# A change to a kernel

A Trainium2 kernel in raw Bass. Each change is traced through the code before it is run; then its result is given, and at the end why.

## The inputs

From the reference program:

~~~python
D_MODEL = 1024
BATCH = 1
SEQ = 256
DEPTH = 1
POOL_WINDOWS = (2, 4, 8, 16)
POOL_GROUPS = len(POOL_WINDOWS)
POOL_GROUP_DIM = D_MODEL // 16
POOL_WIDTH = POOL_GROUPS * POOL_GROUP_DIM
ATTN_PATTERNS = ((128, 1), (512, 4), (2048, 16))
N_ATTN_GROUPS = len(ATTN_PATTERNS)
HEAD_DIM = 64
HEADS_PER_GROUP = 4
N_ATTN_HEADS = N_ATTN_GROUPS * HEADS_PER_GROUP
ATTN_WIDTH = N_ATTN_HEADS * HEAD_DIM
ATTN_OUT_WIDTH = HEADS_PER_GROUP * HEAD_DIM
ROPE_THETA = 10000.0
BLOCK = 128
N_BRANCHES = 2
IN_WIDTH = POOL_WIDTH + 3 * ATTN_WIDTH + N_BRANCHES * D_MODEL
D_FF = ((8 * D_MODEL // 3 + 255) // 256) * 256
N_MOD = 9
EPS = 1e-6
DEPTH_2 = 2
GRID_W = 64
CTX_LEN = 256
N_MIXERS = 2
D_FF_2 = 2816
GMLP_D_FF = 6 * D_MODEL
GMLP_HALF = GMLP_D_FF // 2
CHUNK = 128
GMLP_GROUPS = 8
HEAD_DIM_2 = 128
N_HEADS = D_MODEL // HEAD_DIM_2
N_KV_HEADS = 2
Q_DIM = N_HEADS * HEAD_DIM_2
KV_DIM = N_KV_HEADS * HEAD_DIM_2
Q_BLOCK = 128
LN_EPS = 1e-5
RMS_EPS = 1e-6
N_B = DEPTH_2 // 2
def setup_inputs(seed=0):
    out = dict(first_inputs(seed))
    for name, value in second_inputs(seed + 1).items():
        if name != "x":
            out[name + "_2"] = value
    return out
def setup_inputs(seed=0):
    import zlib
    import numpy as np
    out = dict(_drawn_inputs(seed))
    spreads = {}
    factors = {'b_ada': 3.361,
     'g_norm_ffn1': 6.599,
     'g_norm_mix': 6.662,
     'pool_scale': 3.71,
     'g_norm_ffn2': 7.457,
     'ctx_2': 4.598,
     'b_mod_2': 3.425,
     'gmlp_ln_g_2': 8.0,
     'gmlp_ln_b_2': 8.0,
     'gmlp_b_s_2': 8.0,
     'attn_q_norm_2': 8.0,
     'attn_k_norm_2': 8.0}
    for name, (base, spread) in spreads.items():
        noise = np.random.default_rng([zlib.crc32(name.encode()), seed]).standard_normal(out[name].shape)
        drawn = base * np.exp(spread * noise) if base else spread * noise
        out[name] = __import__('jax').numpy.asarray(drawn.astype(out[name].dtype))
    for name, factor in factors.items():
        out[name] = (out[name] * factor).astype(out[name].dtype)
    return out
~~~

## The kernel

This version passes the check below. Parts that the changes do not touch are left out, as marked.

~~~python
import math
from contextlib import ExitStack
from dataclasses import dataclass
import numpy as np
import concourse.bass as bass
from concourse import mybir
F32 = mybir.dt.float32
F32R = mybir.dt.float32r
I32 = mybir.dt.int32
ALU = mybir.AluOpType
ACT = mybir.ActivationFunctionType
AX = mybir.AxisListType
P = 128
D = 1024
KT = D // P
S = 256
FT = 22
FS = 4
CT = 24
ALPHA = 4.0 ** 0.25
NEG = -1.0e30
SLABS = [[0, 1]] + [list(range(i, i + FS)) for i in range(2, FT, FS)]
ALONE = 3
PAIRS = [[i, i + 1] for i in range(0, SLABS[ALONE][0], 2)]
CSLABS = [list(range(i, i + FS)) for i in range(0, CT, FS)]
LAT, CTX, BOTH = (0, S), (S, 2 * S), (0, 2 * S)
INV2PI = float(np.float32(1.0 / (2.0 * math.pi)))
MAGIC = 12582912.0
PI_PARTS = (6.28125, float(np.float32(2.0 * math.pi - 6.28125)),
            2.0 * math.pi - 6.28125 - float(np.float32(2.0 * math.pi - 6.28125)))
LIM = 3.1415925
VECS = {}
# ... lines 33 to 38 left out
NV = _n
RING = 4
LEAD = 3
BEHIND = 2
EARLY = 6
def halves(r):
    return range(r[0] // S, r[1] // S)
def half_of(h):
    return (h * S, h * S + S)
def slots_of(slabs, base=0, width=FS):
    return {f: base + (n % 2) * width + i for n, slab in enumerate(slabs) for i, f in enumerate(slab)}
SECTIONS = ([(0, n, 0) for n in (1, 0, 2, 4, 3)] + [(1, n, 1) for n in (1, 0, 2)]
            + [(0, n, 0) for n in (5, 6, 7, 8)] + [(1, n, 0) for n in (1, 0, 2)]
            + [(1, n, 2) for n in range(3, 9)] + [(2, n, 2) for n in range(5)] + [(2, n, 0) for n in range(5, 9)])
EARLIER = 21
def section(group, sec, whose):
    if group == 0:
        return ("ma", sec, [(0, 0)], "ba")
    both = [(1, 2 * group - 1), (2, 2 * group)]
    return (f"mm{group - 1}", sec, both[whose:whose + 1] if whose < 2 else both, f"bm{group - 1}")
PIECES = [section(*o) for o in SECTIONS]
def piece_of(which, sec):
    group, half = (which + 1) // 2, (which + 1) % 2 if which else 0
    return min(i for i, o in enumerate(SECTIONS) if o == (group, sec, half) or o == (group, sec, 2))
def mod_tile(m):
    if m < 32:
        return m % 4 // 2, m % 2, m // 4
    return m // 16, m % 16 // 8, m % 8
def mod_number(p, half, j):
    return 4 * j + 2 * p + half if p < 2 else 16 * p + 8 * half + j
def mod_key(which, sec, j=7):
    p = piece_of(which, sec)
    return (mod_number(p, 1, j if p < 2 else 7), [w for _, w in PIECES[p][2]].index(which))
def mod_slot(m):
    return m % 16 if m < 32 else 16 + m % 4
U_FROM = {"w1": ("n1", None), "wpqk": ("nm", None), "wv": ("nm", None), "wg": ("nm", None), "w2": ("n2", None),
# ... lines 75 to 99 left out
class Plan:
    def __init__(self, total):
        self.total = total
        self.stream, self.order = [], []
        self.split = self.fetched = 0
        self.used = {}
        self.uses, self.held, self.turn = [0] * 8, {7}, 0
# ... lines 107 to 109 left out
        self.rate = self.credit = 0.0
        self.norming = False
        self.filler = []
        self.pairs = 0
        self.lows = set()
        self.h_free = {}
        self.squares = 0
        self.tallies = {}
        self.nth_tally = 0
        self.coefs = {}
        self.scaled = set()
        self.last = None
    def put(self, what, **fields):
        w = Work(what, len(self.order), **fields)
        self.order.append(w)
        return w
    def bank(self, hold=False):
        while self.turn % 8 in self.held:
            self.turn += 1
        b = self.turn % 8
        self.turn += 1
        self.uses[b] += 1
        if hold:
            self.held.add(b)
        return (b, self.uses[b])
    def two_banks(self):
        while self.turn % 2 or self.turn % 8 in self.held or (self.turn + 1) % 8 in self.held:
            self.turn += 1
        return (self.bank(), self.bank())
    def fetch(self):
        if self.fetched < self.total:
            self.put("fetch", n=self.fetched)
            self.fetched += 1
    def split_next(self):
        n = self.split
        self.split += 1
        while self.fetched <= n:
            self.fetch()
        self.put("split", n=n)
        self.fetch()
    def chunk(self, name, i, lead=LEAD):
        n = len(self.stream)
        self.stream.append((name, i))
        while self.split <= min(n + lead, self.total - 1):
            self.split_next()
        self.background()
        for f in self.late.pop(n, []):
            f()
        return n
    def later(self, k, f):
        self.late.setdefault(len(self.stream) - 1 + k, []).append(f)
    def flush(self):
        while self.late:
            for f in self.late.pop(min(self.late)):
                f()
    def mod_fetch(self, done):
        m = self.mod_loads
        fresh = m < 16 or 32 <= m < 36
        if m >= self.mod_limit or not (fresh or (m - 16 if m < 32 else m - 4) < done):
            return False
        self.put("modload", n=m)
        self.mod_loads += 1
        return True
    def mod_step(self):
        m = self.mods
        if m >= self.mod_limit:
            return
        self.mods += 1
        while self.mod_loads <= m:
            assert self.mod_fetch(m)
        self.put("mod", n=m)
        while self.mod_fetch(m + 1) and self.mod_loads < m + 18:
            pass
    def mod_until(self, which, sec):
        while self.mods < 16 * max(piece_of(which, sec) + 1, 2):
            self.mod_step()
    def background(self):
        self.credit += self.rate
        for _ in range(0 if self.norming else 2):
            p = self.mods // 16
            cost = (1.0, 1.6)[len(PIECES[p][2]) - 1] if p < len(PIECES) else 1.0
            if self.credit < cost:
                return
            self.credit -= cost
            self.mod_step()
    def column(self, key, kind, which=0, sec=0):
        if kind != "scaled":
            self.mod_until(which, sec)
        at = len(self.coefs)
        self.coefs[key] = at
        self.put("coef", st=kind, at=at, q=which, f=sec, after=key)
        return key
    def fill(self, n=1):
        for _ in range(n):
            while self.filler and next(self.filler[0], "done") == "done":
                self.filler.pop(0)
    def drain(self, g):
        for _ in g:
            pass
    def tally(self, r, centred, before):
        self.nth_tally += 1
        t = dict(n=self.nth_tally, r=r, centred=centred, bank=self.bank(True), todo=[], first=True, before=before)
        self.tallies[r] = t
        return t
    def square(self, t, k):
        self.put("square", n=t["n"], k=k, r=t["r"], j=self.squares, after=t["before"](k))
        t["todo"].append((k, self.squares))
        self.squares += 1
        if len(t["todo"]) > BEHIND:
            self.sums(t)
    def sums(self, t):
        k, j = t["todo"].pop(0)
        self.put("sums", n=t["n"], k=k, r=t["r"], j=j, bank=t["bank"], centred=t["centred"], first=t["first"],
                 final=k == KT - 1)
        t["first"] = False
    def tallied(self, r, eps, fills):
        self.norming = True
        t = self.tallies.pop(r)
        self.fill(min(fills[0], 1))
        while t["todo"]:
            self.sums(t)
        self.put("stat", n=t["n"], r=r, bank=t["bank"], centred=t["centred"], eps=eps)
        self.fill(min(fills[0] - 1, 1))
        self.put("root", n=t["n"], r=r, bank=t["bank"], centred=t["centred"])
        b = t["bank"][0]
        self.held.discard(b)
        if self.turn % 8 == b:
            self.turn += 1
        self.fill(fills[0] - 2)
        return t
    def norm_tiles(self, what, site, t, r, fills, after, **fields):
        for k in range(KT + 1):
            self.put(what, st=site, k=k, n=t["n"], r=r, after=after, **fields)
            if k < KT:
                self.fill(fills[1])
        self.norming = False
    def rms(self, site, which, sec, gain, fills, after, ahead=0):
        if not ahead:
            t = self.tallied(LAT, 1e-6, fills)
        self.column((site, "c"), gain, which, sec + 1)
        for _ in range(ahead):
            self.split_next()
        if ahead:
            t = self.tallied(LAT, 1e-6, fills)
        self.mod_until(which, sec)
        self.norm_tiles("rms", site, t, LAT, fills, after, q=which, f=sec)
    def layer_norm(self, site, l, i, ll, sec, r, keep, fills, after):
        t = self.tallied(r, 1e-5, fills)
        li = 3 * l + i
        w = 1 + 2 * ll + r[0] // S
        self.mod_until(w, sec + 1)
        self.mod_until(w, sec)
        self.column((site, "c"), f"lg{li}", w, sec + 1)
        self.column((site, "b"), f"lb{li}", w, sec + 1)
        self.column((site, "s"), "shift", w, sec)
        self.norm_tiles("ln", site, t, r, fills, after, q=w, f=sec, slab=li)
        if not keep:
            return
        if li not in self.scaled:
            self.scaled.add(li)
            self.column(("ca", li), "scaled", f"lg{li}")
            self.column(("cb", li), "scaled", f"lb{li}")
        for k in range(KT):
            self.later(1 + k // 3, lambda k=k: self.put("rescale", st=site, k=k, r=r, slab=li))
    def project(self, name, i, st, what, r, **fields):
        n = self.chunk(name, i)
        w = self.put(what, st=st, n=n, r=r, bank=self.bank(), **fields)
        self.used[n] = (w.id, 0)
        return w
    def ffn_in(self, st, f, q, r):
        j = self.pairs
        self.pairs += 1
        self.project(st + "i", f, st, "gate", r, f=f, j=j)
        yield
        self.project(st + "i", FT + f, st, "up", r, f=f, j=j)
        self.hidden(st, f, q, j, r)
    def hidden(self, st, f, q, j, r):
        after = tuple(self.h_free[q, h] for h in halves(r) if (q, h) in self.h_free)
        def high():
            self.put("hhi", st=st, f=f, q=q, j=j, r=r, after=after)
            def low():
                self.put("hlo", st=st, f=f, q=q, j=j, r=r)
                self.lows |= {(st, f, h) for h in halves(r)}
            self.later(1, low)
        self.later(1, high)
    def hidden_by_now(self, st, slab, r):
        while any((st, f, h) not in self.lows for f in slab for h in halves(r)):
            for f in self.late.pop(min(self.late)):
                f()
    def out_tile(self, st, n, slab, at, qs, mm, r, c, norm, final):
        per = 8 // len(slab)
        w = self.put("out", st=st, n=c, slab=at, fs=tuple(slab), qs=tuple(qs), k=mm, at=(mm % per) * len(slab), r=r,
                     bank=self.bank())
        if norm is not None and final:
            for h in halves(r):
                q = half_of(h)
                if q not in self.tallies:
                    self.tally(q, norm, lambda k, st=st, at=at, h=h: ("acc", (st, at, k, h)))
                self.square(self.tallies[q], mm)
        return w
    def outer(self, st, w_out, first, slab, at, qs, r, norm=None):
        per = 8 // len(slab)
        for mm in range(KT):
# ... lines 313 to 319 left out
        for q in qs:
            for h in halves(r):
                self.h_free[q, h] = (w.id, 0)
    def outer_halves(self, st, w_out, first, slab, at, qs, norm):
        per, n0 = 8 // len(slab), len(self.stream)
        def half(r):
            for mm in range(KT):
                c = mm // per
# ... lines 328 to 339 left out
        self.filler.append(half(LAT))
    def ffn(self, st, w_out, r, gates, norm, slabs=SLABS, base=0, width=FS, early=0, alone=0, at=0):
        firsts = [sum(len(x) for x in slabs[:n]) for n in range(len(slabs))]
        slots = slots_of(slabs, base, width)
        made = []
        def out(n, norm=None):
            if not made:
                made.append(1)
                for g in gates:
                    self.column(*g)
            return self.outer(st, w_out, firsts[n], slabs[n], n + at, [slots[f] for f in slabs[n]],
                              LAT if n < alone else r, norm)
        for n, slab in enumerate(slabs):
            for f in slab:
                if f >= early:
                    yield from self.ffn_in(st, f, slots[f], LAT if n < alone else r)
                    yield
            if n:
                yield from out(n - 1)
            if 0 < n == alone - 1:
                self.rate = 4.0
        n = len(slabs) - 1
        if r is BOTH:
            self.outer_halves(st, w_out, firsts[n], slabs[n], n + at, [slots[f] for f in slabs[n]], norm)
        else:
            yield from out(n, norm)
    def wide(self, name, st, blk, per, tts, what):
        banks = tuple(self.bank(True) for _ in tts)
        for part in range(KT // per):
            c = self.chunk(name, blk * (KT // per) + part)
            w = self.put(what, st=st, n=c, k=part, f=blk, fs=tuple(tts), banks=banks, final=part == KT // per - 1)
            self.used[c] = (w.id, tts[-1])
            if w.final:
                for b in banks:
                    self.held.discard(b[0])
                if what == "gelu_v":
                    self.later(1, lambda: [self.put("v_stats", f=blk, k=tt) for tt in tts])
            yield
    def through(self, st, name, norm):
        for mm in range(KT):
            w = self.project(name, mm, st, "merge", LAT, k=mm)
            if LAT not in self.tallies:
                self.tally(LAT, norm, lambda k: ("acc", (st, 0, k, 0)))
            self.square(self.tallies[LAT], mm)
        for q in range(2 * FS):
            self.h_free[q, 0] = (w.id, 0)
        return w
def first_stage(p):
    tiles = [(what, f) for f in SLABS[0] for what in ("gate", "up")]
    for what, f in tiles:
        p.stream.append(("w1i", f if what == "gate" else FT + f))
    at = len(p.coefs)
    banks = tuple(p.bank() for _ in tiles)
    def coefs(a, b):
        p.coefs["n1", "c", b - 1] = at
        p.put("coef", st="g1", at=at, f=1, k=a, n=b, after=("n1", "c", b - 1))
    def norm(k, part):
        p.put("rms", st="n1", k=k, n=t["n"], r=LAT, at=part, gates=(("n1", "c", max(k, 3)),))
    def products(k):
        p.put("by_feature", st="w1", k=k, r=LAT, banks=banks)
    for _ in range(16):
        p.mod_step()
    t = p.tallied(LAT, 1e-6, (0, 0))
    coefs(0, 4)
    for k in range(4):
        norm(k, 0)
    norm(4, 2)
    for _ in tiles:
        p.split_next()
    for k in range(4):
        products(k)
    for _ in range(4):
        p.mod_step()
    for k in range(4, KT):
        coefs(k, k + 1)
        norm(k, 1)
        if k < KT - 1:
            p.mod_step()
        norm(k + 1, 2)
        products(k)
        if k < KT - 1:
            for _ in range(3):
                p.mod_step()
    p.norming = False
    for i, (what, f) in enumerate(tiles):
        p.split_next()
        j = p.pairs
        p.put(what, st="w1i", n=i, r=LAT, bank=banks[i], f=f, j=j, after=("first", i))
        p.used[i] = ("first", i)
        if what == "up":
            p.pairs += 1
            p.hidden("w1", f, slots_of(SLABS)[f], j, LAT)
def product_key(w):
    return w.after or (w.id, 0)
def schedule(total):
# ... lines 435 to 442 left out
    for _ in range(RING):
        p.fetch()
    p.put("cond", q=0, n=0)
    t = p.tally(LAT, False, lambda k: None)
    for k in range(KT):
        p.square(t, k)
    first_stage(p)
    for who in (1, 2):
        p.put("condload", q=who, n=who)
        p.put("cond", q=who, n=who)
    p.rate = 1.4
    main = p.ffn("w1", "w1o", LAT, [(("w1", 0), "half", 0, 2)], False, early=2)
    p.put("ctxload")
    for _ in range(8):
        next(main)
    p.rate = 0.72
    p.put("maskload")
    for i in range(14):
# ... lines 461 to 464 left out
    w1_last = (p.order[p.h_free[7, 0][0]].id, 0)
    def context():
        p.column(("nc", "c"), "one", 2, 1)
        p.mod_until(2, 0)
        for k in range(KT):
            p.put("ctxu", st="nc", k=k, r=CTX)
            p.later(4 + k // 2, lambda k=k: p.put("ctxscale", k=k))
            if k % 2:
                yield
        yield from p.ffn("f0", "f0p", CTX, [(("f0", 1), "half", 2, 2)], None, PAIRS, 4, 2)
    p.rate = 1.6
    p.rms("nm", 0, 3, "gm", (0, 0), w1_last)
    p.put("padding")
    for t_ in range(2):
        p.project("wpqk", t_, "wpqk", "pool_in", LAT, k=t_)
    for step in range(4):
        p.put("pool_sum", k=step)
    pending, pooling = [], [0, 1, 2, 3]
    def rope_one():
        i = pending.pop(0)
        p.put("rope1", k=i, bank=p.bank())
    for t_ in range(12):
        p.project("wpqk", 2 + t_, "wpqk", "qk1", LAT, k=t_)
        if pending:
            rope_one()
        elif pooling:
# ... lines 491 to 497 left out
        for _ in p.wide("wv", "wv", blk, 4, (0, 1), "v1"):
# ... lines 499 to 501 left out
    p.rate = 0.9
    p.fill(1)
    for t_ in range(2):
        p.put("pool_map", k=t_, bank=p.bank())
    n1 = 8
# ... lines 507 to 516 left out
    p.rate = 1.6
# ... lines 518 to 520 left out
        nm_last = (w.id, 0)
# ... lines 522 to 524 left out
        p.used[c] = (w.id, 1)
    for q in range(4):
        p.h_free[q, 1] = (w.id, 1)
    p.column(("wo", 0), "whole", 0, 5)
    p.fill(1)
    p.through("wo", "wo", False)
    p.rms("n2", 0, 6, "g2", (3, 1), nm_last)
    p.rate = 1.1
    p.drain(p.ffn("w2", "w2o", LAT, [(("w2", 0), "half", 0, 8)], False))
    p.flush()
    w2_last = p.h_free[7, 0]
    p.put("spatialload")
    t = p.tallied(LAT, 1e-6, (2, 1))
    p.column(("nf", "c"), "gf", 1, 1)
    p.mod_until(1, 0)
    p.column("ca_gf", "scaled", "gf")
    p.norm_tiles("fin", "nf", t, LAT, (2, 1), w2_last)
    for k in range(KT):
        p.put("finscale", k=k)
    p.rate = 1.6
    p.fill(1000)
    p.flush()
    p.drain(p.ffn("f0", "f0o", BOTH, [(("f0", 0), "half", 1, 2)], True, alone=ALONE, at=2))
    p.flush()
    p.mod_until(1, 8)
    p.rate = 0.0
    def last_in(st):
        return max(w.id for w in p.order if w.st == st and w.what in ("up", "gu")), 0
    p.put("closed")
    def gv(blk, tts):
        yield from p.wide("gv", "gv", blk, 2, tts, "gelu_v")
    def gv_ctx():
        for blk in range(2):
            yield from gv(blk, (2, 3))
# ... lines 559 to 570 left out
    def mix():
        c, q, j = mixes.pop(0)
        p.put("mix", f=c, j=j, bank=p.bank())
        p.hidden("go", c, q, j, BOTH)
    p.column(("go", 0), "whole", 1, 5)
    p.column(("go", 1), "whole", 2, 5)
    for n, slab in enumerate(CSLABS):
# ... lines 578 to 597 left out
    for who in (1, 2):
        p.put("condload", q=who, n=2 + who)
        p.put("cond", q=who, n=2 + who)
    def between(sites, l, i, ll, sec, st, g, before):
        kept, p.rate = p.rate, 0.0
        p.layer_norm(sites[1], l, i, ll, sec, CTX, True, (3, 1), last_in(before))
        p.fill(1000)
        def early(r):
            for f in range(EARLY):
                yield from p.ffn_in(st, f, slots_of(SLABS)[f], r)
                yield
# ... lines 609 to 612 left out
        p.rate = kept
# ... lines 614 to 616 left out
    p.rate = 3.2
    between(("l01", "c01"), 0, 1, 0, 6, "f1", 8, "gu")
    p.rate = 3.2
    between(("l02", "c02"), 0, 2, 1, 0, "f2", 2, "f1")
    p.put("mapload")
    def heads(t_, slot, r):
        p.project("aqk", t_, "aqk", "qk2", r, k=t_, f=slot)
        p.later(2, lambda: p.put("squares2", f=slot, r=r, bank=p.bank()))
    def kv_ctx():
        for t_ in range(2):
            heads(8 + t_, 8 + 2 * t_ + 1, CTX)
            yield
        yield from p.wide("av", "av", 0, 4, (2, 3), "v2")
# ... lines 630 to 634 left out
    for t_ in range(2):
        heads(8 + t_, 8 + 2 * t_, LAT)
    p.drain(p.wide("av", "av", 0, 4, (0, 1), "v2"))
    def norm_head(slot, i, rope):
        steps = [lambda: p.put("spread", f=slot, k=i),
                 lambda: p.put("headnorm", f=slot, k=i, bank=p.bank())]
        return steps + ([lambda: p.put("rope2", f=slot, k=i, bank=p.bank())] if rope else [])
    def by_chunk(steps):
        steps[0]()
        for i, f in enumerate(steps[1:]):
            p.later(1 + i, f)
    for t_ in range(8):
# ... lines 647 to 660 left out
    n2, steps = 16, {}
# ... lines 662 to 676 left out
    p.column(("ao", 0), "whole", 3, 5)
    p.through("ao", "ao", True)
    qk_last = max(w.id for w in p.order if w.what == "qk2"), 0
    p.layer_norm("l11", 1, 1, 1, 6, LAT, True, (0, 0), qk_last)
    p.drain(p.ffn("f3", "f3o", LAT, [(("f3", 0), "half", 3, 8)], True))
    p.flush()
    t = p.tallied(LAT, 1e-5, (0, 0))
    for k in range(KT):
# ... lines 685 to 688 left out
    def __init__(self, sem, known):
        self.sem, self.known, self.at, self.n = sem, known, {}, 0
    def of(self, key):
        return self.known[key] if self.known else 1
    def tell(self, key):
        self.n += 1
        assert key not in self.at, key
        self.at[key] = self.n
        return self.sem
class Queue:
    def __init__(self, e):
        self.e, self.passed = e, {}
    def wait_ge(self, signal, key):
        self.wait_sem(signal.sem, signal.of(key))
    def wait_sem(self, sem, value):
        if self.passed.get(id(sem), 0) < value:
            self.passed[id(sem)] = value
            self.e.wait_ge(sem, value)
SIGNALS = (
# ... lines 708 to 714 left out
def build(nc, T, out, plan, known):
    ctx = ExitStack()
    with ctx:
        def sb(name, shape, dt=F32):
            return ctx.enter_context(nc.sbuf_tensor(name, shape, dt))
        def sem(name):
            return ctx.enter_context(nc.semaphore(name))
        raw = sb("raw", [P, RING, 1024])
        whi = sb("whi", [P, RING, 1024], F32R)
        wlo = sb("wlo", [P, RING, 1024], F32R)
        X = sb("X", [P, KT, 512])
        Uh = sb("Uh", [P, KT, 512], F32R)
        Ul = sb("Ul", [P, KT, 512], F32R)
        Hh = sb("Hh", [P, 2 * FS, 512], F32R)
        Hl = sb("Hl", [P, 2 * FS, 512], F32R)
        SA = sb("SA", [P, 2, 512])
        GT = sb("GT", [P, 2, 512])
        SQ = sb("SQ", [P, 4, S])
        RS = sb("RS", [P, 2, 2, S])
        NT = sb("NT", [P, 2, 2, S])
        SCR = sb("SCR", [P, 12288])
        GW = sb("GW", [P, 3072])
        V = sb("V", [P, NV])
        M = sb("M", [P, 5 * 72])
        CF = sb("CF", [P, 60 * 8])
        MODS = sb("MODS", [P, 1024])
# ... lines 741 to 744 left out
        PS = ctx.enter_context(nc.psum_tensor("PS", [P, 8, 512], F32))
# ... lines 746 to 753 left out
        def vec(name, j=0):
            a, _ = VECS[name]
            return V[:, a + j:a + j + 1]
        def vecs(name):
            base = name.rstrip("0123456789") if name[:2] in ("lg", "lb") else name
            a = VECS[base][0] + (8 * int(name[2:]) if base != name else 0)
            return V[:, a:a + 8]
        def cf(key):
            i = plan.coefs[key]
            return CF[:, 8 * i:8 * i + 8]
        def mod(which, sec):
            return M[:, which * 72 + sec * 8:which * 72 + sec * 8 + 8]
        def mod_use(m):
            return m // 16 + 1 if m < 32 else (m - 32) // 4 + 1
        ROWS = [SCR[:, 8192 + 1024 * i:9216 + 1024 * i] for i in range(3)]
        COND = [ROWS[0], ROWS[1], ROWS[2], ROWS[0], ROWS[1]]
        MB = [SCR[:, 512 * i:512 * i + 512] for i in range(16)] + [MODS[:, 0:512], MODS[:, 512:1024],
# ... lines 771 to 774 left out
        CM = SCR[:, 4608:6400]
# ... lines 776 to 779 left out
        PRS = [SCR[:, 6400:7168], GW[:, 0:768], GW[:, 768:1536]]
        PTS = [GW[:, 1536:2304].rearrange("p (t n) -> p t n", n=P), GW[:, 2304:3072].rearrange("p (t n) -> p t n", n=P)]
# ... lines 782 to 785 left out
        PAD = 16
        PD = GW[:, 0:2720].rearrange("p (w t n) -> p w t n", w=5, t=2)
        YP = [(Hh[:, t, S:2 * S], Hl[:, t, S:2 * S]) for t in range(4)]
        SG = [SCR[:, 512 * i:512 * (i + 1)] for i in range(4)]
        VN = SCR[:, :].rearrange("p (t n) -> p t n", t=4)
# ... lines 791 to 800 left out
        def flat_banks(banks):
            b = banks[0][0]
            return PS[:, b:b + 2, :].rearrange("p b n -> p (b n)")
        def head_of(slot):
            if slot < 8:
                return q2[:, slot, :]
            t, h = (slot - 8) // 2, (slot - 8) % 2
            return k2[:, t, h * S:(h + 1) * S]
        def inv_of(slot, n=1):
            return small[:, 40 + 2 * slot:40 + 2 * (slot + n)]
        def find(what, **fields):
            (w,) = [w for w in plan.order if w.what == what and all(
                {"k": w.k, "f": w.f, "st": w.st}[a] == b for a, b in fields.items())]
            return w
# ... lines 815 to 817 left out
        def sync(e):
            on = Queue(e)
            for w in plan.order:
# ... lines 821 to 827 left out
                elif w.what == "modload":
# ... lines 829 to 831 left out
                    elif m >= 36:
                        on.wait_ge(s["modded"], (m - 4, len(PIECES[(m - 4) // 16][2]) - 1))
                    if m >= EARLIER * 16:
                        on.wait_ge(s["matmul"], last_mix)
                    piece, half, j = mod_tile(m)
                    name, sec, _, _ = PIECES[piece]
                    e.dma_start(MB[mod_slot(m)], T[name][sec, 8 * half + j]).then_inc(s_mod[mod_slot(m)], 16)
                elif w.what == "xload":
                    e.dma_start(X[:, :, 0:S], T["xT"]).then_inc(s_x, 16)
# ... lines 841 to 843 left out
                elif w.what == "fetch":
                    if w.n >= RING:
                        on.wait_ge(s["wlo"], w.n - RING)
                    name, i = plan.stream[w.n]
                    e.dma_start(raw[:, w.n % RING, :], T[name][i]).then_inc(s_raw[w.n % RING], 16)
# ... lines 849 to 866 left out
        def tensor(e):
            on = Queue(e)
            def claim(bank):
                if bank[1] > 1:
                    name, key = emptied.get((bank[0], bank[1] - 1), ("whi", 0))
                    on.wait_ge(s[name], key)
            def three(o, lh, ll, rh, rl, start, stop):
                e.matmul(o, ll, rh, start=start, stop=False)
                e.matmul(o, lh, rl, start=False, stop=False)
                return e.matmul(o, lh, rh, start=False, stop=stop)
            def weights(n, j):
                c = slice(j * P, (j + 1) * P)
                return whi[:, n % RING, c], wlo[:, n % RING, c]
            def u_ready(st, k, r):
                for h in halves(r):
                    on.wait_ge(s["ulo"], (U_FROM[st][h], k))
            for w in plan.order:
                lo, hi = w.r
# ... lines 885 to 892 left out
                                 skip_group_check=True)
                    e.matmul(PS[:, w.bank[0], S:2 * S], ones[:, :], SQ[:, w.j % 4, :], start=w.first and not w.centred,
                             stop=w.final, skip_group_check=True).then_inc(s["matmul"].tell(("sums", w.j)), 1)
                elif w.what == "by_feature":
                    for i, b in enumerate(w.banks):
                        on.wait_ge(s["wlo"], i)
                        on.wait_ge(s["ulo"], ("n1", w.k))
                        m = three(PS[:, b[0], lo:hi], *weights(i, w.k), Uh[:, w.k, lo:hi], Ul[:, w.k, lo:hi],
                                  w.k == 0, w.k == KT - 1)
                        if w.k == KT - 1:
                            m.then_inc(s["matmul"].tell(("first", i)), 1)
                elif w.what in ("gate", "up") and w.after:
                    pass
                elif w.what in ("gate", "up", "pool_in", "qk1", "sigmoid", "gu", "qk2"):
                    on.wait_ge(s["wlo"], w.n)
                    claim(w.bank)
                    for k in range(KT):
# ... lines 910 to 913 left out
                elif w.what == "out":
                    on.wait_ge(s["wlo"], w.n)
                    claim(w.bank)
                    nk = len(w.fs)
# ... lines 918 to 923 left out
                elif w.what == "merge":
                    on.wait_ge(s["wlo"], w.n)
                    claim(w.bank)
                    for k in range(KT):
# ... lines 928 to 934 left out
                elif w.what in ("v1", "gelu_v", "v2"):
                    on.wait_ge(s["wlo"], w.n)
                    per, n = (2, 512) if w.what == "gelu_v" else (4, 256)
                    for b, tt in zip(w.banks, w.fs):
# ... lines 939 to 1068 left out
        def scalar(e):
            on = Queue(e)
            def done_with(bank, name, key):
                emptied[bank] = (name, key)
            for w in plan.order:
# ... lines 1074 to 1102 left out
                elif w.what == "rms" and w.k < KT and w.at != 2:
                    on.wait_ge(s["normed"], (w.st, w.k))
                    on.wait_ge(s["modded"], mod_key(w.q, w.f, w.k))
                    if w.after:
                        on.wait_ge(s["matmul"], w.after)
                    e.activation(Uh[:, w.k, lo:hi], NT[:, 0, w.k % 2, :], ACT.Identity,
                                 bias=mod(w.q, w.f)[:, w.k:w.k + 1]).then_inc(s["uhi"].tell((w.st, w.k)), 1)
                elif w.what in ("ln", "fin", "ctxu") and w.k < KT:
# ... lines 1111 to 1116 left out
                    elif w.what == "fin":
                        g, bias = cf(("nf", "c")), mod(1, 0)
                        on.wait_ge(s["coef"], ("nf", "c"))
                        on.wait_ge(s["modded"], mod_key(1, 0))
                        on.wait_ge(s["normed"], (w.st, w.k - w.k % 2))
# ... lines 1122 to 1126 left out
                    if w.after:
                        on.wait_ge(s["matmul"], w.after)
                    e.activation(Uh[:, w.k, lo:hi], src, ACT.Identity, scale=g, bias=bias).then_inc(
                        s["uhi"].tell((w.st, w.k)), 1)
                    if w.k >= 2:
                        on.wait_ge(s["ulo"], (w.st, w.k - 2))
                    e.activation(NT[:, lo // S, w.k % 2, :], src, ACT.Identity, scale=g, bias=bias).then_inc(
                        s["ufull"].tell((w.st, w.k)), 1)
                elif w.what == "rescale":
                    x = X[:, w.k, lo:hi]
                    on.wait_ge(s["coef"], ("cb", w.slab))
                    on.wait_ge(s["ufull"], (w.st, w.k))
                    e.activation(x, x, ACT.Identity, scale=cf(("ca", w.slab))[:, w.k:w.k + 1],
                                 bias=cf(("cb", w.slab))[:, w.k:w.k + 1]).then_inc(s["rescaled"].tell((w.st, w.k)), 1)
                elif w.what == "ctxscale":
                    x = X[:, w.k, S:2 * S]
                    on.wait_ge(s["ufull"], ("nc", w.k))
                    e.activation(x, x, ACT.Copy, scale=ALPHA).then_inc(s["rescaled"].tell(("nc", w.k)), 1)
                elif w.what == "finscale":
                    x = X[:, w.k, 0:S]
                    on.wait_ge(s["coef"], "ca_gf")
                    on.wait_ge(s["ufull"], ("nf", w.k))
                    e.activation(x, x, ACT.Copy, scale=cf("ca_gf")[:, w.k:w.k + 1]).then_inc(
                        s["rescaled"].tell(("nf", w.k)), 1)
                elif w.what == "gate":
                    on.wait_ge(s["matmul"], product_key(w))
                    if w.j >= 2:
                        on.wait_ge(s["product"], w.j - 2)
                    e.activation(SA[:, w.j % 2, lo:hi], PS[:, b, lo:hi], ACT.Silu).then_inc(s["gated"].tell(w.j), 1)
                    done_with(w.bank, "gated", w.j)
                elif w.what == "hhi":
                    on.wait_ge(s["product"], w.j)
                    for m in w.after:
                        on.wait_ge(s["matmul"], m)
                    e.activation(Hh[:, w.q, lo:hi], GT[:, w.j % 2, lo:hi], ACT.Copy).then_inc(s["hhi"].tell(w.j), 1)
                elif w.what == "rotary" and w.k == 13:
                    on.wait_ge(s["angle"], 12)
                    e.activation(sinT, sc0, ACT.Sin).then_inc(s["table"].tell("sin"), 1)
                    e.activation(cosT, sc1, ACT.Sin).then_inc(s["table"].tell("cos"), 1)
                elif w.what == "pool_in":
                    on.wait_ge(s["matmul"], (w.id, 0))
                    on.wait_ge(s["padded"], 0)
                    e.activation(PD[:, 0, w.k, PAD:PAD + S], PS[:, b, 0:S], ACT.Copy).then_inc(s["pool_x"].tell(w.k), 1)
                    done_with(w.bank, "pool_x", w.k)
                elif w.what == "qk1":
                    on.wait_ge(s["matmul"], (w.id, 0))
                    on.wait_ge(s["modded"], (31, 0))
                    dst = q_sb[:, w.k, :] if w.k < 6 else k_sb[:, w.k - 6, :]
                    e.activation(dst, PS[:, b, 0:S], ACT.Copy).then_inc(s["qk_x"].tell(w.k), 1)
# ... lines 1176 to 1287 left out
        def vector(e):
            on = Queue(e)
            def done_with(bank, name, key):
                emptied[bank] = (name, key)
            X_FROM = {"w1": (None, None), "wo": ("w1", None), "w2": ("wo", None), "f0": ("nf", "nc"), "go": ("l00", "c00"),
                      "f1": ("l01", "c01"), "f2": ("l02", "c02"), "ao": ("l10", None), "f3": ("l11", None)}
            def x_before(st, at, k, h):
                if at and (st, at - 1, k, h) in s["acc"].at:
                    on.wait_ge(s["acc"], (st, at - 1, k, h))
                    return
                was = X_FROM[st][h]
                if was is None:
                    on.wait_sem(s_x, 16)
                elif was in ("w1", "wo"):
                    on.wait_ge(s["acc"], (was, 5 if was == "w1" else 0, k, h))
                else:
                    on.wait_ge(s["rescaled"], (was, k))
            def accumulate(st, at, k, r, bank, m):
                for h in halves(r):
                    l, u = half_of(h)
                    on.wait_ge(s["matmul"], m)
                    on.wait_ge(s["coef"], (st, h))
                    x_before(st, at, k, h)
                    e.scalar_tensor_tensor(out=X[:, k, l:u], in0=PS[:, bank[0], l:u], scalar=cf((st, h))[:, k:k + 1],
                                           in1=X[:, k, l:u], op0=ALU.mult, op1=ALU.add).then_inc(
                        s["acc"].tell((st, at, k, h)), 1)
                    done_with(bank, "acc", (st, at, k, h))
            def after_angle(key):
                if key:
                    on.wait_ge(s["angle"], key - 1)
# ... lines 1318 to 1358 left out
                            e.tensor_scalar(o, mod(w.q, w.f), 0.5 if kind == "half" else 1.0, None,
                                            ALU.mult).then_inc(s["coef"].tell(key), 1)
# ... lines 1361 to 1663 left out
def tiles_k(w, order=None):
    m = w.shape[1] // P
    t = w.reshape(KT, P, m, P).transpose(2, 1, 0, 3).reshape(m, P, D)
    return np.ascontiguousarray(t if order is None else t[order])
def tiles_slab(w, slabs):
    out = []
    for s in slabs:
        n = len(s)
        t = w[s[0] * P:(s[-1] + 1) * P].reshape(n, P, KT, P).transpose(2, 0, 1, 3)
        out.append(t.reshape(n, 8, P, P).transpose(0, 2, 1, 3).reshape(n, P, D))
    return np.ascontiguousarray(np.concatenate(out))
def tiles_wide(w, n):
    nb, kk = w.shape[1] // n, D // n
    t = w.reshape(KT // kk, kk, P, nb, n).transpose(3, 0, 2, 1, 4)
    return np.ascontiguousarray(t.reshape(nb * (KT // kk), P, D))
def by_feature(v):
    return np.asarray(v).reshape(-1, P).T
def kernel(**inputs):
# ... lines 1682 to 1685 left out
    I = {k: _np.asarray(v) for k, v in inputs.items()}
# ... lines 1687 to 1692 left out
    parts = {
# ... lines 1694 to 1697 left out
        "fr": _np.tile(inv, 4),
# ... lines 1699 to 1714 left out
    a["wpqk"] = tiles_k(w[:, 0:256 + 1536])
# ... lines 1716 to 1737 left out
    at = 0
# ... lines 1739 to 1757 left out
    c2[:, 0:256] = _np.tile(_np.cos(ang).T, (2, 1))
    c2[:, 256:512] = _np.tile(_np.sin(ang).T, (2, 1))
# ... lines 1760 to 1765 left out
    for _ in range(2):
        nc = _bacc.Bacc("TRN2", target_bir_lowering=False, num_devices=1, dynamic_dma_scratch_size=4096)
        T = {}
        for name in a:
            v = arrays[f"in_{name}"]
            T[name] = nc.dram_tensor(f"in_{name}", v.shape, _mybir.dt.from_np(v.dtype), kind="ExternalInput").ap()
        out = nc.dram_tensor("out_0", (D, S), F32, kind="ExternalOutput").ap()
# ... lines 1773 to 1776 left out
~~~

## The check

Each version is built for the chip and then run in the instruction-level simulator with its race detector on. The run must end, and the outputs must be finite and agree with the reference within bounds. A version can fail by a data race, a semaphore race, a deadlock, NaN or inf, wrong values, a read of memory that it has not written, or a refusal by the build. The simulator fills memory that was never written with NaN and refuses most reads of bytes that still belong to an earlier tile. The race detector takes semaphore waits and drains, with what follows from them, as order. Queue order serves between TensorE's matmuls and transposes, except in the row-tile case below; on another engine it does not order a compute instruction's write after an earlier compute instruction's read, whatever the distance. It also counts as data races, when nothing orders them, two engines on one PSUM bank and 32-partition quadrant, reads included; two matmuls from different row tiles of one tiling mode into one bank and quadrant; and two Pool instructions in which different Q7 cores both read or both write the same 16 partitions, the cores being counted from each operand's start partition. A wait on an engine's compute instruction covers its earlier compute instructions. Most reads of SBUF or PSUM bytes last written under another tensor's name are refused, padding included.

## Change 1, to the kernel above

~~~diff
--- before.py
+++ after.py
@@ -62,10 +62,10 @@
     return min(i for i, o in enumerate(SECTIONS) if o == (group, sec, half) or o == (group, sec, 2))
 def mod_tile(m):
     if m < 32:
-        return m % 4 // 2, m % 2, m // 4
+        return m % 2, m % 4 // 2, m // 4
     return m // 16, m % 16 // 8, m % 8
 def mod_number(p, half, j):
-    return 4 * j + 2 * p + half if p < 2 else 16 * p + 8 * half + j
+    return 4 * j + 2 * half + p if p < 2 else 16 * p + 8 * half + j
 def mod_key(which, sec, j=7):
     p = piece_of(which, sec)
     return (mod_number(p, 1, j if p < 2 else 7), [w for _, w in PIECES[p][2]].index(which))
@@ -114,6 +114,7 @@
         self.lows = set()
         self.h_free = {}
         self.squares = 0
+        self.gated = {}
         self.tallies = {}
         self.nth_tally = 0
         self.coefs = {}
@@ -237,23 +238,23 @@
             self.turn += 1
         self.fill(fills[0] - 2)
         return t
-    def norm_tiles(self, what, site, t, r, fills, after, **fields):
+    def norm_tiles(self, what, site, t, r, fills, after, first=None, **fields):
         for k in range(KT + 1):
             self.put(what, st=site, k=k, n=t["n"], r=r, after=after, **fields)
+            if first and k:
+                self.products(first, k - 1)
             if k < KT:
                 self.fill(fills[1])
         self.norming = False
-    def rms(self, site, which, sec, gain, fills, after, ahead=0):
-        if not ahead:
-            t = self.tallied(LAT, 1e-6, fills)
+    def rms(self, site, which, sec, gain, fills, after, tiles):
+        first = self.feature_tiles(*tiles)
+        t = self.tallied(LAT, 1e-6, fills)
         self.column((site, "c"), gain, which, sec + 1)
-        for _ in range(ahead):
-            self.split_next()
-        if ahead:
-            t = self.tallied(LAT, 1e-6, fills)
         self.mod_until(which, sec)
-        self.norm_tiles("rms", site, t, LAT, fills, after, q=which, f=sec)
-    def layer_norm(self, site, l, i, ll, sec, r, keep, fills, after):
+        self.norm_tiles("rms", site, t, LAT, fills, after, first, q=which, f=sec)
+        return first
+    def layer_norm(self, site, l, i, ll, sec, r, keep, fills, after, tiles=None):
+        first = self.feature_tiles(*tiles) if tiles else None
         t = self.tallied(r, 1e-5, fills)
         li = 3 * l + i
         w = 1 + 2 * ll + r[0] // S
@@ -262,25 +263,50 @@
         self.column((site, "c"), f"lg{li}", w, sec + 1)
         self.column((site, "b"), f"lb{li}", w, sec + 1)
         self.column((site, "s"), "shift", w, sec)
-        self.norm_tiles("ln", site, t, r, fills, after, q=w, f=sec, slab=li)
+        self.norm_tiles("ln", site, t, r, fills, after, first, q=w, f=sec, slab=li)
         if not keep:
-            return
+            return first
         if li not in self.scaled:
             self.scaled.add(li)
             self.column(("ca", li), "scaled", f"lg{li}")
             self.column(("cb", li), "scaled", f"lb{li}")
         for k in range(KT):
             self.later(1 + k // 3, lambda k=k: self.put("rescale", st=site, k=k, r=r, slab=li))
+        return first
+    def feature_tiles(self, st, names):
+        first = len(self.stream)
+        for i, (name, j) in enumerate(names):
+            self.chunk(name, j, LEAD - i)
+        for i in range(len(names)):
+            self.used[first + i] = ("feature", first + i)
+        return dict(st=st, r=LAT, n=first, banks=tuple(self.bank() for _ in names))
+    def products(self, t, k):
+        self.put("products", k=k, **t)
+    def of_feature(self, what, t, i, st, **fields):
+        self.put(what, st=st, n=t["n"] + i, r=t["r"], bank=t["banks"][i], after=("feature", t["n"] + i), **fields)
+    def ffn_tiles(self, st):
+        return (st, [(st + "i", 0), (st + "i", FT), (st + "i", 1)])
+    def begin_ffn(self, st, t):
+        j = self.pairs
+        self.pairs += 2
+        self.of_feature("gate", t, 0, st + "i", f=0, j=j)
+        self.of_feature("up", t, 1, st + "i", f=0, j=j)
+        self.hidden(st, 0, slots_of(SLABS)[0], j, t["r"])
+        self.of_feature("gate", t, 2, st + "i", f=1, j=j + 1)
+        self.gated[st, 1, t["r"]] = j + 1
     def project(self, name, i, st, what, r, **fields):
         n = self.chunk(name, i)
         w = self.put(what, st=st, n=n, r=r, bank=self.bank(), **fields)
         self.used[n] = (w.id, 0)
         return w
     def ffn_in(self, st, f, q, r):
-        j = self.pairs
-        self.pairs += 1
-        self.project(st + "i", f, st, "gate", r, f=f, j=j)
-        yield
+        if (st, f, r) in self.gated:
+            j = self.gated[st, f, r]
+        else:
+            j = self.pairs
+            self.pairs += 1
+            self.project(st + "i", f, st, "gate", r, f=f, j=j)
+            yield
         self.project(st + "i", FT + f, st, "up", r, f=f, j=j)
         self.hidden(st, f, q, j, r)
     def hidden(self, st, f, q, j, r):
@@ -384,19 +410,19 @@
         for q in range(2 * FS):
             self.h_free[q, 0] = (w.id, 0)
         return w
-def first_stage(p):
-    tiles = [(what, f) for f in SLABS[0] for what in ("gate", "up")]
-    for what, f in tiles:
-        p.stream.append(("w1i", f if what == "gate" else FT + f))
+def first_norm(p):
+    name, names = p.ffn_tiles("w1")
+    for x in names:
+        p.stream.append(x)
+    tiles = dict(st=name, r=LAT, n=0, banks=tuple(p.bank() for _ in names))
+    for i in range(len(names)):
+        p.used[i] = ("feature", i)
     at = len(p.coefs)
-    banks = tuple(p.bank() for _ in tiles)
     def coefs(a, b):
         p.coefs["n1", "c", b - 1] = at
         p.put("coef", st="g1", at=at, f=1, k=a, n=b, after=("n1", "c", b - 1))
     def norm(k, part):
         p.put("rms", st="n1", k=k, n=t["n"], r=LAT, at=part, gates=(("n1", "c", max(k, 3)),))
-    def products(k):
-        p.put("by_feature", st="w1", k=k, r=LAT, banks=banks)
     for _ in range(16):
         p.mod_step()
     t = p.tallied(LAT, 1e-6, (0, 0))
@@ -404,10 +430,10 @@
     for k in range(4):
         norm(k, 0)
     norm(4, 2)
-    for _ in tiles:
+    for _ in names:
         p.split_next()
     for k in range(4):
-        products(k)
+        p.products(tiles, k)
     for _ in range(4):
         p.mod_step()
     for k in range(4, KT):
@@ -415,20 +441,15 @@
         norm(k, 1)
         if k < KT - 1:
             p.mod_step()
+        else:
+            p.split_next()
         norm(k + 1, 2)
-        products(k)
+        p.products(tiles, k)
         if k < KT - 1:
             for _ in range(3):
                 p.mod_step()
     p.norming = False
-    for i, (what, f) in enumerate(tiles):
-        p.split_next()
-        j = p.pairs
-        p.put(what, st="w1i", n=i, r=LAT, bank=banks[i], f=f, j=j, after=("first", i))
-        p.used[i] = ("first", i)
-        if what == "up":
-            p.pairs += 1
-            p.hidden("w1", f, slots_of(SLABS)[f], j, LAT)
+    p.begin_ffn("w1", tiles)
 def product_key(w):
     return w.after or (w.id, 0)
 def schedule(total):
@@ -446,15 +467,15 @@
     t = p.tally(LAT, False, lambda k: None)
     for k in range(KT):
         p.square(t, k)
-    first_stage(p)
+    first_norm(p)
+    p.rate = 1.4
+    main = p.ffn("w1", "w1o", LAT, [(("w1", 0), "half", 0, 2)], False, early=1)
+    for _ in range(9):
+        next(main)
     for who in (1, 2):
         p.put("condload", q=who, n=who)
-        p.put("cond", q=who, n=who)
-    p.rate = 1.4
-    main = p.ffn("w1", "w1o", LAT, [(("w1", 0), "half", 0, 2)], False, early=2)
+        p.later(3, lambda who=who: p.put("cond", q=who, n=who))
     p.put("ctxload")
-    for _ in range(8):
-        next(main)
     p.rate = 0.72
     p.put("maskload")
     for i in range(14):
@@ -473,10 +494,10 @@
                 yield
         yield from p.ffn("f0", "f0p", CTX, [(("f0", 1), "half", 2, 2)], None, PAIRS, 4, 2)
     p.rate = 1.6
-    p.rms("nm", 0, 3, "gm", (0, 0), w1_last)
+    first = p.rms("nm", 0, 3, "gm", (0, 0), w1_last, ("wpqk", [("wpqk", t_) for t_ in range(3)]))
     p.put("padding")
     for t_ in range(2):
-        p.project("wpqk", t_, "wpqk", "pool_in", LAT, k=t_)
+        p.of_feature("pool_in", first, t_, "wpqk", k=t_)
     for step in range(4):
         p.put("pool_sum", k=step)
     pending, pooling = [], [0, 1, 2, 3]
@@ -484,7 +505,10 @@
         i = pending.pop(0)
         p.put("rope1", k=i, bank=p.bank())
     for t_ in range(12):
-        p.project("wpqk", 2 + t_, "wpqk", "qk1", LAT, k=t_)
+        if t_:
+            p.project("wpqk", 2 + t_, "wpqk", "qk1", LAT, k=t_)
+        else:
+            p.of_feature("qk1", first, 2, "wpqk", k=t_)
         if pending:
             rope_one()
         elif pooling:
@@ -528,23 +552,24 @@
     p.column(("wo", 0), "whole", 0, 5)
     p.fill(1)
     p.through("wo", "wo", False)
-    p.rms("n2", 0, 6, "g2", (3, 1), nm_last)
+    p.begin_ffn("w2", p.rms("n2", 0, 6, "g2", (3, 1), nm_last, p.ffn_tiles("w2")))
     p.rate = 1.1
-    p.drain(p.ffn("w2", "w2o", LAT, [(("w2", 0), "half", 0, 8)], False))
+    p.drain(p.ffn("w2", "w2o", LAT, [(("w2", 0), "half", 0, 8)], False, early=1))
     p.flush()
     w2_last = p.h_free[7, 0]
     p.put("spatialload")
+    first = p.feature_tiles(*p.ffn_tiles("f0"))
     t = p.tallied(LAT, 1e-6, (2, 1))
     p.column(("nf", "c"), "gf", 1, 1)
     p.mod_until(1, 0)
     p.column("ca_gf", "scaled", "gf")
-    p.norm_tiles("fin", "nf", t, LAT, (2, 1), w2_last)
+    p.norm_tiles("fin", "nf", t, LAT, (2, 1), w2_last, first)
+    p.begin_ffn("f0", first)
     for k in range(KT):
         p.put("finscale", k=k)
     p.rate = 1.6
     p.fill(1000)
-    p.flush()
-    p.drain(p.ffn("f0", "f0o", BOTH, [(("f0", 0), "half", 1, 2)], True, alone=ALONE, at=2))
+    p.drain(p.ffn("f0", "f0o", BOTH, [(("f0", 0), "half", 1, 2)], True, alone=ALONE, at=2, early=1))
     p.flush()
     p.mod_until(1, 8)
     p.rate = 0.0
@@ -677,8 +702,8 @@
     p.column(("ao", 0), "whole", 3, 5)
     p.through("ao", "ao", True)
     qk_last = max(w.id for w in p.order if w.what == "qk2"), 0
-    p.layer_norm("l11", 1, 1, 1, 6, LAT, True, (0, 0), qk_last)
-    p.drain(p.ffn("f3", "f3o", LAT, [(("f3", 0), "half", 3, 8)], True))
+    p.begin_ffn("f3", p.layer_norm("l11", 1, 1, 1, 6, LAT, True, (0, 0), qk_last, p.ffn_tiles("f3")))
+    p.drain(p.ffn("f3", "f3o", LAT, [(("f3", 0), "half", 3, 8)], True, early=1))
     p.flush()
     t = p.tallied(LAT, 1e-5, (0, 0))
     for k in range(KT):
@@ -893,15 +918,17 @@
                                  skip_group_check=True)
                     e.matmul(PS[:, w.bank[0], S:2 * S], ones[:, :], SQ[:, w.j % 4, :], start=w.first and not w.centred,
                              stop=w.final, skip_group_check=True).then_inc(s["matmul"].tell(("sums", w.j)), 1)
-                elif w.what == "by_feature":
+                elif w.what == "products":
                     for i, b in enumerate(w.banks):
-                        on.wait_ge(s["wlo"], i)
-                        on.wait_ge(s["ulo"], ("n1", w.k))
-                        m = three(PS[:, b[0], lo:hi], *weights(i, w.k), Uh[:, w.k, lo:hi], Ul[:, w.k, lo:hi],
+                        on.wait_ge(s["wlo"], w.n + i)
+                        if w.k == 0:
+                            claim(b)
+                        u_ready(w.st, w.k, w.r)
+                        m = three(PS[:, b[0], lo:hi], *weights(w.n + i, w.k), Uh[:, w.k, lo:hi], Ul[:, w.k, lo:hi],
                                   w.k == 0, w.k == KT - 1)
                         if w.k == KT - 1:
-                            m.then_inc(s["matmul"].tell(("first", i)), 1)
-                elif w.what in ("gate", "up") and w.after:
+                            m.then_inc(s["matmul"].tell(("feature", w.n + i)), 1)
+                elif w.what in ("gate", "up", "pool_in", "qk1") and w.after:
                     pass
                 elif w.what in ("gate", "up", "pool_in", "qk1", "sigmoid", "gu", "qk2"):
                     on.wait_ge(s["wlo"], w.n)
@@ -1164,12 +1191,12 @@
                     e.activation(sinT, sc0, ACT.Sin).then_inc(s["table"].tell("sin"), 1)
                     e.activation(cosT, sc1, ACT.Sin).then_inc(s["table"].tell("cos"), 1)
                 elif w.what == "pool_in":
-                    on.wait_ge(s["matmul"], (w.id, 0))
+                    on.wait_ge(s["matmul"], product_key(w))
                     on.wait_ge(s["padded"], 0)
                     e.activation(PD[:, 0, w.k, PAD:PAD + S], PS[:, b, 0:S], ACT.Copy).then_inc(s["pool_x"].tell(w.k), 1)
                     done_with(w.bank, "pool_x", w.k)
                 elif w.what == "qk1":
-                    on.wait_ge(s["matmul"], (w.id, 0))
+                    on.wait_ge(s["matmul"], product_key(w))
                     on.wait_ge(s["modded"], (31, 0))
                     dst = q_sb[:, w.k, :] if w.k < 6 else k_sb[:, w.k - 6, :]
                     e.activation(dst, PS[:, b, 0:S], ACT.Copy).then_inc(s["qk_x"].tell(w.k), 1)
~~~

### Trace

1. The hunks in order.
   - `mod_tile`/`mod_number`: order of modulation tiles 0..31.
   - `Plan.gated`: new dictionary.
   - `norm_tiles`: emits `products` for feature k-1 after norm tile k, then `fill`.
   - `rms`, `layer_norm`: call `feature_tiles` before `tallied`.
   - New `feature_tiles`, `products`, `of_feature`, `ffn_tiles`, `begin_ffn`: three weight chunks, three PSUM banks, keys `("feature", n)`.
   - `ffn_in`: reuses a gate already made.
   - `first_norm`: three tiles instead of four.
   - Schedule: main w1 starts earlier, `cond` is delayed, and nm, n2, nf and l11 use the new path.
   - Tensor: `products` branch with `claim`.
   - Scalar: `product_key` for `pool_in` and `qk1`.

2. Modulation order. New: m = 4j + 2·half + p, with inverse p = m%2, half = m%4//2, j = m//4. For m = 0, 1, 2, 3 this gives (0,0,0), (1,0,0), (0,1,0), (1,1,0); m = 18 gives (0,1,4); m = 31 gives (1,1,7). The functions are inverses. Does `first_norm` have its columns in time? Sixteen steps give j = 0..3. Four more give m = 16..19. Then coef 4 needs m = 18 and the norm shift needs m = 19. Each later k adds four, ending at 32 before k = 7. The key is satisfied. How the vector joins the halves is left out, so nothing is concluded from it.

3. `first_norm` banks. The tally takes bank 0 and the tiles take 1, 2, 3, all at use 1, so `claim` adds no wait. Each bank holds its own group, with start at k = 0 and stop at k = 7. One `first_mm` clears bits only in its own bank, as the Trainium skill's PSUM page describes, so interleaving three banks is sound. Streams 0, 1, 2 are w1i 0, 22, 1. Three splits, then a fourth at k = 7, fill the four ring slots; no split reuses a slot before its products. Closed.

4. w1 continuation. `early=1` leaves f = 1. `gated["w1",1,LAT]` supplies j, so only the up is projected: one yield. The f = 2..5 tiles give eight more. Nine `next` calls match. The later `cond` calls come well before piece 5 (m = 80): about thirteen modulation tiles pass at rate 1.4 from 32. Closed as far as the printed lines go.

5. nm. `feature_tiles` uses leads 3, 2, 1, so from first chunk n the splits reach n+3 each time. `fills=(0,0)`, so nothing enters between the banks' allocation and their products. Evacuation by `pool_in`, `pool_in`, `qk1` waits on `product_key`. l11 also has `(0,0)`. Both close.

6. n2: `fills=(3,1)`. `tallied` calls `fill` for 1, 1 and 1 step, and `norm_tiles` fills once for each k = 0..7. That is eleven filler steps between `feature_tiles` and `begin_ffn`. The filler is `context()`: four yields of `ctxu` pairs, then an ffn over five PAIRS. A gate or up step there calls `project`, meaning `chunk` plus `bank()`. The line that appends it is left out, as is the number of fills spent in attention. The printed `fills` at n2 and nf, followed by `p.fill(1000)`, place remaining context work here.

7. Question: what does a filler chunk do to the ring at n2? Let the feature chunks be n, n+1, n+2, with splits up to n+3. The filler chunk is n+3 with default `lead=LEAD`, so `while self.split <= n + 6` puts splits n+4, n+5 and n+6 before the filler's own projection. Split n+4 writes slot (n+4)%4 = n%4, still owned by feature tile n. `used[n] = ("feature", n)` is the release, and that increment sits on the k = 7 matmul. The split handler is left out, but a slot whose last reader is `used[n]` can be overwritten safely only after it.

8. Following that wait: `("feature", n)` needs `ulo` of n2 for k = 7, which needs scalar's `rms` activation for k = 7. That activation stands later in `plan.order` than split n+4. If split n+4 waits on its engine for feature n, that engine never gets to the norm work that produces feature n. If the fill came with k already above 0 but below 7, the same holds, since scalar's `rms` activation for k = 7 is still later. This is a cycle, unless the filler is empty.

9. Banks at n2, from printed lines only. `feature_tiles` calls `self.bank()` without hold. Bank 7 is held, leaving seven; after the three feature banks at most four others remain, the tally's included once released. The fifth filler bank is therefore feature bank F1, at the next use. Even if all four `ctxu` steps came first, steps 5..11 make seven allocations, and the fifth falls at the k = 5 fill, before the k = 7 products. The filler's tensor work runs `claim`: `emptied[(F1, use)]` is `("gated", j)`. Scalar's gate waits `product_key(w)` = `("feature", n)`, issued by tensor after this very wait. Tensor waits on scalar and scalar on tensor: a closed cycle from printed code.

10. nf: `fills=(2,1)`, ten steps, with the same allocation and the same cycle if context work is left. In addition, `begin_ffn("f0")` takes j and j+1 but leaves the up of j+1 until after `p.fill(1000)`. A context gate at j+3 does `on.wait_ge(s["product"], w.j - 2)`, the product of j+1, whose up is later in the order. Two remaining context pairs would stop there too. The removed `p.flush()` itself only defers closures; the following chunks release them.

11. `gated` key clash: context uses (f0, 1, CTX), the main ffn (f0, 1, LAT). Slab 0 with `alone=3` runs LAT. No clash. `u_ready` gives n2 for w2 and nm for wpqk; the halves of LAT are 0 only. Operands of `products` are the same SBUF tiles and PSUM banks as before, with legal shapes [128, 256].

12. Weighing. The norm interleaving is sound where nothing fills in. At n2 and nf the filler takes ring slots and unheld banks in the middle of open groups, and three separate waits point forward in plan order. The first met is at n2, in the ring or at `claim`. The remaining doubt is whether context is exhausted before n2 in the lines left out. Forecast: the simulation stops with the engines waiting on each other.

Verdict before the run: it deadlocks (chance of passing: 17 in 100).

### Result

The version deadlocked.

~~~text
DeadlockException: Deadlock detected!
simulate(): machine quiescent with 29 timeline(s) still parked — deadlock:
  core 0 I-18088: parked on SemWait { wait: SyncWait { sync_type: semaphore, id: 100, ant_name: Some("s_matmul"), wait_mode: sem_ge_imm, wait_value: Some(297), wait_reg: None }, receive_overhead_ns: 8 }
  core 0 I-22388: parked on SemWait { wait: SyncWait { sync_type: semaphore, id: 101, ant_name: Some("s_whi"), wait_mode: sem_ge_imm, wait_value: Some(145), wait_reg: None }, receive_overhead_ns: 7 }
  core 0 I-28027: parked on SemWait { wait: SyncWait { sync_type: semaphore, id: 133, ant_name: Some("s_wlo"), wait_mode: sem_ge_imm, wait_value: Some(145), wait_reg: None }, receive_overhead_ns: 0 }
  core 0 I-29530: parked on SemWait { wait: SyncWait { sync_type: semaphore, id: 96, ant_name: Some("barrier_Pool_Activation_PE_DVE_SP_gather"), wait_mode: sem_ge_imm, wait_value: Some(4), wait_reg: None }, receive_overhead_ns: 8 }
  core 0 I-4032: parked on SemWait { wait: SyncWait { sync_type: semaphore, id: 108, ant_name: Some("s_gated"), wait_mode: sem_ge_imm, wait_value: Some(33), wait_reg: None }, receive_overhead_ns: 29 }
[cut]
~~~

## Trying a fix

Steps 7 to 9 found it, at n2. `s_whi` and `s_wlo` 145 are split 144, likely chunk n+4; `s_matmul` 297 its `("feature", n)`; `s_gated` 33 a filler's `claim`. The context must finish before n2, which clears step 10's nf too.

~~~diff
--- before.py
+++ after.py
@@ -551,5 +551,5 @@
         p.h_free[q, 1] = (w.id, 1)
     p.column(("wo", 0), "whole", 0, 5)
-    p.fill(1)
+    p.fill(1000)
     p.through("wo", "wo", False)
     p.begin_ffn("w2", p.rms("n2", 0, 6, "g2", (3, 1), nm_last, p.ffn_tiles("w2")))
~~~

`p.fill(1000)` empties `p.filler` before `through`, so the fills at n2 and nf put nothing between feature chunks and their products, and no context gate meets the unfinished f = 1 pair at nf. Ring, bank and `product` waits then point backwards. The context work stays in the CTX half, with the same chunk total. The new risk is a fault at nf or l11 that this stop hid, or modulation work drawn earlier; passing is likelier than not. Chance of passing: 74 in 100.

The patched version passed the check.

The run confirms that finishing the context ahead of n2 cures the stop; the patched version was not run on a chip. It gives up placing context work among the n2 norm steps, and among those of nf where any would have been left. "The context must finish before n2" is too strong: its fills could also wait until after `begin_ffn` and the up of its second pair, when the feature products, the gates that empty their banks and the open pair are all placed ahead of them. `feature_tiles` still holds no bank, so work filled in between would need `bank(True)` there, and ring slots too, of which the three feature tiles leave only one.

## Why change 1 failed

The deciding rule is from the code: an in-order stream must not wait for anything that depends on work placed behind it in the same stream. A ring slot is released only by the last product of its tile, so no engine may wait for that slot ahead of its own work that this product needs; nor may a matmul that claims an open group's bank stand ahead of the products that close the group. The split handler is left out, so the ring wait is inferred from `used` and the parked semaphores; the bank cycle can be read from printed lines.

Before the change, the chunks of `w2` and `f0` were taken only after the norm, so the fills met no open feature group. A chip would hang too.

The trace in hindsight. The forecast was right. Steps 7 to 9 decided it, ring and bank cycle both.

Step 9 is too firm in its timing. Its "Even if all four `ctxu` steps came first" is only a worst case. The slip is in "The fifth filler bank is therefore feature bank F1", which holds only as a latest case. The tally's bank is still held while the first fills run, so with bank 7 and three feature banks only three others are free then, and the fourth allocation can be the feature bank.

Step 10's product wait at nf was not reached in the failing run. The patched version keeps `begin_ffn` before `p.fill(1000)` there, but that fill then finds no context work.

Step 6 rested on the unprinted line that appends the filler; the result settles the doubt whether context work was left at n2.

To carry over. When a plan generator keeps several accumulation groups open while background work may be inserted, check that the inserted work cannot claim their banks or ring slots before the instruction that closes them.
